# A change to a kernel

A Trainium2 kernel in Tile. Each change is traced through the code before it is run; then its result is given, and at the end why.

## The inputs

From the reference program:

~~~python
D_MODEL = 2048
BATCH = 1
SEQ = 1024
DEPTH = 1
CTX_LEN = 256
GRID_W = 64
MIX_WIDTH = D_MODEL
M_WIDTH = MIX_WIDTH // 2
R_WIDTH = MIX_WIDTH - M_WIDTH
M_HEADS = 4
M_DV = M_WIDTH // M_HEADS
M_DQK = M_DV // 2
M_QK = M_HEADS * M_DQK
M_CHUNK = 64
R_BLOCKS = 16
R_BLOCK = R_WIDTH // R_BLOCKS
CONV_W = 4
CONV_PAD = (1, 2)
LRU_C = 8.0
EPS = 1e-6
IN_SIZES = (M_QK, M_QK, M_WIDTH, M_WIDTH, M_WIDTH, 4 * M_HEADS, R_WIDTH, R_WIDTH)
IN_WIDTH = sum(IN_SIZES)
IN_SPLITS = [int(s) for s in np.cumsum(IN_SIZES)[:-1]]
kernel_name = 'hymba_mlstm_rglru_prefix_dit'
_first_inputs = setup_inputs
_narrow_inputs = setup_inputs
~~~

## The kernel

This version passes the check below. Parts that the changes do not touch are left out, as marked.

~~~python
import heapq
from contextlib import ExitStack, nullcontext
import concourse.bass as bass
import concourse.tile as tile
from concourse import mybir
from concourse._compat import with_exitstack
from concourse.masks import make_identity
F32 = mybir.dt.float32
F32R = mybir.dt.float32r
AX = mybir.AxisListType
AF = mybir.ActivationFunctionType
ALU = mybir.AluOpType
MUL, ADD, SUB, MAX, MIN = ALU.mult, ALU.add, ALU.subtract, ALU.max, ALU.min
PSUM = bass.MemoryType.PSUM
DRAM = bass.MemoryType.DRAM
D = 2048
KT = D // 128
SEQ = 1024
CTX = 256
GW = 64
GR = SEQ // GW
NH = 4
NCX = SEQ // 128
NCC = CTX // 128
EPS = 1e-6
O_Q, O_K, O_V, O_O, O_Z, O_G, O_XR, O_ZR = 0, 512, 1024, 2048, 3072, 4096, 4112, 5136
KSC = 128.0 ** -0.5
TINY = 2.0 ** -100
NRG = 8
T512 = 0.23
NRAW, NPC, SRG = 2, 3, 11
YB, K0, K1 = 2, 4, 10
W1, W2, PA = 1, 3, 0
OSP = 3
GWB = 2
NRS = 6
XCK, CT0, LEAD, FQ = -1, 7, 0, 1
NXR, NXP, GB, YD0, YJ0 = 0, 3, 1, 2, 0
BXR, BXP, BN = 1, 0, 6
P = dict(split=100, dma=100, mm=0, evac=0, cgates=0, chead=0, xgates=10, qk=80, scan=0, ctxrg=0, xrg=0, gt=0, y=30, fill=0, A=0, mv=0, hx=0)
T256 = 0.09
T257 = 0.434
def hp(tc, offset):
    return tc.high_priority(offset) if offset else nullcontext()
class Clock:
    def __init__(self, tc):
        self.tc = tc
        self.t = 0.0
        self.heap = []
        self.n = 0
        self.busy = False
    def spawn(self, gen, delay=0.0, pri=0):
        self.n += 1
        heapq.heappush(self.heap, (self.t + delay, self.n, gen, pri))
    def _step(self):
        w, _, gen, pri = heapq.heappop(self.heap)
        self.t = max(self.t, w)
        self.busy = True
        try:
# ... lines 60 to 67 left out
    def pe(self, dt):
        self.t += dt
    def tick(self, dt):
        end = self.t + dt
        while self.heap and self.heap[0][0] <= end:
            t0 = self.t
            self._step()
            end += max(0.0, self.t - max(t0, min(end, self.t)))
        self.t = max(self.t, end)
    def until(self, cond):
        n = 0
        while not cond():
            assert self.heap, "nothing left to run"
            self._step()
            n += 1
            assert n < 200000, "no progress"
    def drain(self):
        while self.heap:
            self._step()
class Slots:
    def __init__(self, clk, pool, tag, n, shape, dtype=F32):
        self.clk, self.pool, self.tag, self.n, self.shape, self.dt = clk, pool, tag, n, shape, dtype
        self.live = 0
        self.k = 0
    def now(self, shape=None, dtype=None):
        assert self.live < self.n, self.tag
        self.live += 1
        self.k += 1
        return self.pool.tile(shape or self.shape, dtype or self.dt, tag=self.tag, bufs=self.n,
                              name=f"{self.tag}_{self.k}")
    def main(self, shape=None, dtype=None):
        self.clk.until(lambda: self.live < self.n)
        return self.now(shape, dtype)
    def get(self, shape=None, dtype=None):
        while self.live >= self.n:
            yield 0.5
        return self.now(shape, dtype)
    def free(self, k=1):
        self.live -= k
class Ring:
    def __init__(self, tc, pool, nraw, npc, raw_el, pc_el):
        self.tc, self.nc, self.pool = tc, tc.nc, pool
        self.nraw, self.npc, self.raw_el, self.pc_el = nraw, npc, raw_el, pc_el
        self.raws = []
        self.pieces = []
        self.dest = {}
        self.raw_t = {}
        self.pc_t = {}
        self.nd = 0
        self.ns = 0
        self.x = None
        self.pri = 0
    def add(self, n, cols, loads, per, dest=None):
        r = len(self.raws)
        self.raws.append((n, cols, loads))
        ids = []
        for k0 in range(0, n, per):
            ids.append(len(self.pieces))
            self.pieces.append((r, k0, min(per, n - k0), cols))
            if dest:
                self.dest[len(self.pieces) - 1] = dest[k0 // per]
        return ids
    def widen(self, pool, nraw, npc, raw_el, pc_el):
        self.x = (pool, self.nd, nraw, self.ns, npc, raw_el, pc_el)
        for _ in range(nraw):
            self._dma()
    def _room(self, tag, i, dtype):
        n, el = (self.nraw, self.raw_el) if tag == "raw" else (self.npc, self.pc_el)
        pool, name = self.pool, f"{tag}{i}"
        if self.x:
            raw = tag == "raw"
            i0, nx, elx = self.x[1:3] + self.x[5:6] if raw else self.x[3:5] + self.x[6:7]
            if (i - i0) % (n + nx) >= n:
                pool, n, el, tag = self.x[0], nx, elx, tag + "x"
        return pool.tile([128, el], dtype, tag=tag, bufs=n, name=name)
# ... lines 143 to 146 left out
        n, cols, loads = self.raws[r]
# ... lines 148 to 150 left out
        for c0, src in loads:
# ... lines 152 to 156 left out
    def start(self):
        for _ in range(self.nraw):
            self._dma()
# ... lines 160 to 163 left out
        r, k0, n, cols = self.pieces[p]
        assert n * cols <= self.pc_el
        src = self.raw_t[r][:, k0:k0 + n, :]
# ... lines 167 to 170 left out
        hi, lo = hl
# ... lines 172 to 179 left out
    def flush(self):
        while self.ns < len(self.pieces):
            self._split()
    def get(self, p):
        if p - 1 not in self.dest:
            self.pc_t.pop(p - 1, None)
        while self.ns < min(p + self.npc + (self.x[4] if self.x else 0), len(self.pieces)):
            self._split()
        return self.pc_t[p]
@with_exitstack
def tile_hymba(ctx: ExitStack, tc: tile.TileContext, x, c, cx, c_ctx, w_mod, b_mod, norm_g, w_in, b_gate,
               conv_qk_w, conv_qk_b, m_norm_g, conv_r_w, conv_r_b, w_rg, b_rg, lru_lambda, w_out, final_g, out):
    nc = tc.nc
    PE, DVE, ACT, POOL, SP = nc.tensor, nc.vector, nc.scalar, nc.gpsimd, nc.sync
# ... lines 194 to 197 left out
    wmod_k = w_mod.rearrange("(k p) n -> p k n", p=128)
    wout_k = w_out.rearrange("(k p) n -> p k n", p=128)
    clk = Clock(tc)
    def lpool(name, **kw):
        return tc.tile_pool(name=name, bufs=1, reuse_waits="tile", **kw)
    const = ctx.enter_context(tc.tile_pool(name="const", bufs=1))
    dram = ctx.enter_context(tc.tile_pool(name="scr", bufs=1, space=DRAM))
    mmp = ctx.enter_context(tc.tile_pool(name="mmp", bufs=2, space=PSUM))
    mxp = ctx.enter_context(tc.tile_pool(name="mxp", bufs=4, space=PSUM))
    hxp = ctx.enter_context(tc.tile_pool(name="hx", bufs=1))
    ringp = ctx.enter_context(tc.tile_pool(name="ring", bufs=1))
    yD = dram.tile([16, 128, SEQ], F32, name="yD")
    niD = dram.tile([2, 8, SEQ], F32, name="niD")
    nicD = dram.tile([2, 8, NCC], F32, name="nicD")
    cstD = dram.tile([8, 128, 257], F32, name="cstD")
    gtD = dram.tile([1, D], F32, name="gtD")
    pre = dram.tile([2, 128, SEQ], F32, name="preD")
    xrcD = dram.tile([NRG, 128, CTX], F32, name="xrcD")
    mm_n = [0]
    def mm_tile():
        mm_n[0] += 1
        return mmp.tile([128, 1024], F32, tag="mm", name=f"mm{mm_n[0]}")
    def mx_tile():
        mm_n[0] += 1
        return mxp.tile([128, 512], F32, tag="mx", name=f"mx{mm_n[0]}")
    ident = const.tile([128, 128], F32, name="ident")
    make_identity(nc, ident)
    ones = const.tile([128, 128], F32, name="ones")
    tri = [const.tile([128, 128], F32, name=f"tri{d}") for d in range(2)]
    msk = [const.tile([128, 128], F32, name=f"msk{d}") for d in range(2)]
    POOL.memset(ones, 1.0)
    for d, (st, cm) in enumerate(((1, -1), (-1, 1))):
        POOL.affine_select(out=tri[d], in_=ones, pattern=[[st, 128]], compare_op=ALU.is_ge, fill=0.0,
                           base=0, channel_multiplier=cm)
        POOL.tensor_scalar(out=msk[d], in0=tri[d], scalar1=-1.0, scalar2=1e30, op0=ADD, op1=MUL)
    eps = const.tile([128, 1], F32, name="eps")
    tiny = const.tile([128, 1], F32, name="tiny")
    DVE.memset(eps, EPS)
    DVE.memset(tiny, TINY)
    sel = const.tile([128, 2], F32, name="sel")
    DVE.tensor_tensor(out=sel, in0=ident[:, 0:2], in1=ident[:, 32:34], op=ADD)
    DVE.tensor_tensor(out=sel, in0=sel, in1=ident[:, 64:66], op=ADD)
    DVE.tensor_tensor(out=sel, in0=sel, in1=ident[:, 96:98], op=ADD)
    cols = const.tile([128, 184], F32, name="cols")
    silc = const.tile([128, 16], F32, name="silc")
    bgate = const.tile([128, 16], F32, name="bgate")
    b1sc = const.tile([128, 16], F32, name="b1sc")
    negS = const.tile([128, 16], F32, name="negS")
    hafS = const.tile([128, 16], F32, name="hafS")
    rini = const.tile([128, 16], F32, name="rini")
    m0 = const.tile([64, 1], F32, name="m0")
    cG, cSH, cSC, cQW, cQB, cRW, cRB, cBR, cLM, cMG = 0, 16, 32, 48, 80, 88, 120, 128, 160, 176
    def col(base, i):
        return cols[:, base + i:base + i + 1]
    hxh = {}
    ring = Ring(tc, ringp, NRAW, NPC, 1088, 544)
    hcp = tc.tile_pool(name="hc", bufs=1, side="right")
    hcs = hcp.__enter__()
    hch = hcs.tile([128, KT, CTX], F32R, name="hch")
    pap = lpool("pa", side="right")
    pa = pap.__enter__()
    def win(k0, n, c0, w):
        return win_k[:, k0:k0 + n, c0:c0 + w]
# ... lines 261 to 263 left out
    def add_ct(key, c0):
        pcs[key] = sum([ring.add(8, 128, [(0, win(k, 8, c0, 128))], 4) for k in range(0, 16, 8)], [])
    def add_v(key, h, gates):
        if gates:
            pcs[key] = sum([ring.add(4, 272, [(0, win(k, 4, O_V + h * 256, 256)), (256, win(k, 4, O_G, 16))], 2)
                            for k in range(0, 16, 4)], [])
        else:
            pcs[key] = sum([ring.add(4, 256, [(0, win(k, 4, O_V + h * 256, 256))], 2)
                            for k in range(0, 16, 4)], [])
# ... lines 273 to 288 left out
    RG_ORDER = [0, 1, 2, 3, 4, 5, 6, 7]
# ... lines 290 to 292 left out
    KORD = list(range(8)) + [8 + i for i in RG_ORDER]
    for hf in range(2):
        for db in range(4):
            pcs["out", hf, db] = []
    def add_out(hf, db, j):
        n = 2 if j + 1 < KT and KORD[j + 1] == KORD[j] + 1 else 1
        dest = None
        if (hf, db) == (1, 3):
            def mk(jj):
                return lambda: [t[jj][:, 0:512].rearrange("p (a b) -> p a b", a=1) for t in (hxh, hxl)]
            dest = [mk(jj) for jj in range(j, j + n)]
        pcs["out", hf, db] += ring.add(
            n, 512, [(0, wout_k[:, KORD[j]:KORD[j] + n, db * 512:(db + 1) * 512])], 1, dest)
        return j + n
    for hf in range(2):
        extra, turn = 0, 0
        for db in range(4 - hf):
            j = 0
            while j < KT:
                j = add_out(hf, db, j)
                turn += 1
                if hf and turn % OSP == 0 and extra < KT:
                    extra = add_out(1, 3, extra)
        while hf and extra < KT:
            extra = add_out(1, 3, extra)
    hxl, hcl, X, Xc = {}, {}, {}, {}
    for k in range(KT):
        X[k] = hxp.tile([128, NCX, 128], F32, tag="xl", bufs=KT, name=f"X{k}")
        SP.dma_start(out=X[k], in_=x[:, k * 128:(k + 1) * 128].rearrange("(a p) c -> p a c", p=128))
    rowt = pa.tile([128, 512], F32, tag="ft", bufs=1, name="rowt")
    rows_c, sgc = rowt[0:32, 0:128], rowt[0:32, 384:512]
    rows1, rows2 = rowt[:, 128:256], rowt[:, 256:384]
    ACT.dma_start(out=rows_c[0:16, :], in_=c.rearrange("o (k p) -> (o k) p", p=128))
    ACT.dma_start(out=rows_c[16:32, :], in_=c_ctx.rearrange("(k p) -> k p", p=128))
    NWM = 4
    wm_t = {}
    wm_n = {"next": 0, "pa": 0, "xh": 0, "hx": 0}
    def wm_fill(limit=4 * KT):
        while wm_n["next"] < min(limit, 4 * KT):
            n = wm_n["next"]
            if wm_n["pa"] < NWM:
                pool, tag, bufs = pa, "wm", NWM
            elif wm_n["xh"] + wm_n["hx"] < KT - 1 and wm_n["hx"] < KT - 2:
                pool, tag, bufs = hxp, "xh", KT
            else:
                return
            where = "pa" if tag == "wm" else "xh"
            wm_n[where] += 1
            wm_n["next"] += 1
            k, q = n // 4, n % 4
            t = pool.tile([128, 4, 256], F32, tag=tag, bufs=bufs, name=f"wm{k}_{q}")
            for s, base in ((0, D), (1, 0)):
                SP.dma_start(out=t[:, :, s * 128:(s + 1) * 128],
                             in_=wmod_k[:, 4 * q:4 * q + 4, base + k * 128:base + (k + 1) * 128])
            wm_t[k, q] = (t, where)
    wm_fill(4)
    silP = pa.tile([128, KT, 32], F32, name="silP")
    POOL.memset(silP, 0.0)
    act(out=sgc, in_=rows_c, func=AF.Sigmoid)
    DVE.tensor_tensor(out=sgc, in0=sgc, in1=rows_c, op=MUL)
    pt = mx_tile()
    PE.transpose(out=pt[:, 0:32], in_=sgc, identity=ident[0:32, 0:32])
    DVE.tensor_copy(out=silc, in_=pt[:, 0:16])
    DVE.tensor_copy(out=silP[:, :, 0], in_=pt[:, 0:16])
    DVE.tensor_copy(out=silP[:, :, 1], in_=pt[:, 16:32])
    pm_t = {}
    wm_n["go"] = False
    def mv_piece(k, q):
        if k >= KT:
            return
        if q == 0:
            pm_t[k] = mx_tile()
        w, where = wm_t.pop((k, q))
        with hp(tc, P['mv']):
            for j in range(4):
                PE.matmul(out=pm_t[k][32 * j:32 * j + 32, 0:256], lhsT=silP[:, 4 * q + j, :], rhs=w[:, j, :],
                          start=(q == 0), stop=(q == 3), tile_position=(0, 32 * j))
        wm_n[where] -= 1
        if wm_n["go"]:
            wm_fill()
    ssa = pa.tile([128, KT, 4], F32, name="ssa")
    pm_s = {}
    def mv_copy(k):
        if k < KT:
            pm_s[k] = pa.tile([128, 256], F32, tag="pmS", bufs=1, name=f"pmS{k}")
            act(out=pm_s[k], in_=pm_t[k][:, 0:256], func=AF.Copy)
    def mv_fin(k):
        if k not in pm_s:
            return
        pm, pmS = pm_t.pop(k), pm_s.pop(k)
        for i in range(2):
            PE.transpose(out=pm[:, 256 + 128 * i:384 + 128 * i], in_=pmS[:, 128 * i:128 * i + 128], identity=ident)
        DVE.tensor_reduce(out=ssa[:, k, :], in_=pm[:, 256:512].rearrange("p (i g s) -> p i s g", g=4, s=32)[:, :, 0:2, :],
                          axis=AX.X, op=ADD)
        DVE.tensor_scalar(out=ssa[:, k, 0:2], in0=ssa[:, k, 0:2], scalar1=b1sc[:, k:k + 1], scalar2=col(cG, k),
                          op0=ADD, op1=MUL)
        DVE.tensor_scalar(out=ssa[:, k, 2:4], in0=ssa[:, k, 2:4], scalar1=col(cSH, k), scalar2=None, op0=ADD)
# ... lines 390 to 398 left out
    ACT.dma_start(out=bgate, in_=b_gate.broadcast_to([128, 16]))
    pt = mx_tile()
    PE.transpose(out=pt[:, 0:128], in_=rows1, identity=ident)
    PE.transpose(out=pt[:, 128:184], in_=rows2[0:56, :], identity=ident[0:56, 0:56])
    DVE.tensor_copy(out=cols, in_=pt[:, 0:184])
    DVE.tensor_scalar(out=b1sc, in0=cols[:, cSC:cSC + 16], scalar1=1.0, scalar2=None, op0=ADD)
    for q in range(4):
        mv_piece(0, q)
    mv_copy(0)
    mv_fin(0)
    def load_ctx():
        for kc in range(KT):
            Xc[kc] = hcs.tile([128, NCC, 128], F32, tag="cl", bufs=KT, name=f"Xc{kc}")
            SP.dma_start(out=Xc[kc], in_=cx[:, kc * 128:(kc + 1) * 128].rearrange("(a p) c -> p a c", p=128))
    wm_fill(4 * W1)
    ring.start()
    wm_fill(4 * W2)
    if XCK < 0:
        load_ctx()
    wm_n["go"] = True
    wm_fill()
    mv_n = [4]
    def mv_some(n, limit):
        for _ in range(n):
            i = mv_n[0]
            if i >= min(4 * KT, 4 * limit):
                return
            mv_piece(i // 4, i % 4)
            mv_n[0] += 1
            if i % 4 == 3:
                mv_copy(i // 4)
            if i % 4 == FQ and i >= 4:
                mv_fin(i // 4 - 1)
    def mv_need(k):
        mv_some(max(0, 4 * k + 4 - mv_n[0]), KT)
        if k in pm_s:
            mv_fin(k)
    def log1p_exp_neg(z, den, t, t2):
        DVE.tensor_scalar(out=den, in0=z, scalar1=2.0, scalar2=None, op0=ADD)
        DVE.reciprocal(out=den, in_=den)
        DVE.tensor_tensor(out=t, in0=z, in1=den, op=MUL)
        DVE.tensor_tensor(out=t2, in0=t, in1=t, op=MUL)
        DVE.tensor_scalar(out=den, in0=t2, scalar1=1.0 / 17, scalar2=None, op0=MUL)
        for k in (15, 13, 11, 9, 7, 5, 3):
            DVE.scalar_tensor_tensor(out=den, in0=den, scalar=1.0 / k, in1=t2, op0=ADD, op1=MUL)
        DVE.scalar_tensor_tensor(out=t, in0=den, scalar=1.0, in1=t, op0=ADD, op1=MUL)
        return t
    lam = cols[:, cLM:cLM + 16]
    spw = pa.tile([128, 4, 16], F32, name="spw")
    sp_z = spw[:, 0, :]
    DVE.scalar_tensor_tensor(out=sp_z, in0=lam, scalar=-1.0, in1=lam, op0=MUL, op1=MAX)
    act(out=sp_z, in_=sp_z, func=AF.Exp, scale=-1.0)
    spt = log1p_exp_neg(sp_z, spw[:, 1, :], spw[:, 2, :], spw[:, 3, :])
    DVE.tensor_scalar(out=hafS, in0=lam, scalar1=-1.0, scalar2=0.0, op0=MUL, op1=MAX)
    DVE.scalar_tensor_tensor(out=hafS, in0=spt, scalar=2.0, in1=hafS, op0=MUL, op1=ADD)
    DVE.tensor_scalar(out=negS, in0=hafS, scalar1=-8.0, scalar2=None, op0=MUL)
    DVE.tensor_scalar(out=hafS, in0=hafS, scalar1=4.0, scalar2=None, op0=MUL)
    def row_norms(T, n, tag, tile_fn, width, r):
        ssp = pa.tile([128, n, KT], F32, name=tag + "p")
        w = n * 128
        per = width // w
        for k in range(KT):
            if k % per == 0:
                sq = tile_fn()
            o = (k % per) * w
            act(out=sq[:, o:o + w], in_=T[k].rearrange("p a c -> p (a c)"), func=AF.Square)
            if k % per == per - 1:
                DVE.tensor_reduce(out=ssp[:, :, k - per + 1:k + 1].rearrange("p a k -> p k a"),
                                  in_=sq.rearrange("p (k a c) -> p k a c", a=n, c=128), axis=AX.X, op=ADD)
                yield
        DVE.tensor_reduce(out=r, in_=ssp, axis=AX.X, op=ADD)
        act(out=r, in_=r, func=AF.Sqrt, scale=1.0 / D, bias=eps)
        DVE.reciprocal(out=r, in_=r)
    rx = pa.tile([128, NCX], F32, name="rx")
    rc = pa.tile([128, NCC], F32, name="rc")
    for _ in row_norms(X, NCX, "nx", mm_tile, 1024, rx):
        pass
    rc_gen = row_norms(Xc, NCC, "nc", mx_tile, 512, rc)
    def scale_rows(T, r, k, n):
        if k < KT:
            POOL.tensor_tensor(out=T[k], in0=T[k], in1=r.unsqueeze(2).to_broadcast([128, n, 128]), op=MUL)
    acc = [mm_tile() for _ in range(2)]
    def main_a(k, q):
        if k < 0:
            return
        hi, lo = wA[k]
        for hf in range(2):
            m = q // 2
            ts = slice(512 * hf, 512 * hf + 512)
            cs = slice(128 * m, 128 * m + 128)
            o = acc[m][:, ts]
            if q % 2 == 0:
                PE.matmul(out=o, lhsT=hi[:, cs], rhs=hxh[k][:, ts], start=(k == 0), stop=False)
                PE.matmul(out=o, lhsT=hi[:, cs], rhs=hxl[k][:, ts], start=False, stop=False)
            else:
                PE.matmul(out=o, lhsT=lo[:, cs], rhs=hxh[k][:, ts], start=False, stop=(k == KT - 1))
    wA = {}
    ctx_k = 0
    def to_hx(k, src, s, oh, ol, w, v):
        ft = pa.tile([128, 512], F32, tag="ft", bufs=1, name=f"ft{mm_n[0]}_{s}")[:, 0:w]
        with hp(tc, P['hx']):
            act(out=oh, in_=v(src), func=AF.Identity, scale=ssa[:, k, s:s + 1], bias=ssa[:, k, 2 + s:3 + s])
            DVE.tensor_scalar(out=v(ft), in0=v(src), scalar1=ssa[:, k, s:s + 1], scalar2=ssa[:, k, 2 + s:3 + s],
                              op0=MUL, op1=ADD)
            DVE.tensor_tensor(out=ol, in0=v(ft), in1=oh.bitcast(F32), op=SUB)
    for eng, o in ((DVE, slice(0, 4)), (POOL, slice(4, 8))):
        eng.tensor_tensor(out=X[0][:, o, :], in0=X[0][:, o, :],
                          in1=rx[:, o].unsqueeze(2).to_broadcast([128, 4, 128]), op=MUL)
    scale_rows(X, rx, 1, NCX)
    mv_some(4 * LEAD, KT)
    for k in range(KT + 1):
        ring.pri = k >= PA
        if k == XCK:
            load_ctx()
        if k < KT:
            scale_rows(X, rx, k + 2, NCX)
            for hf in range(2):
                xt = mx_tile()
                for tt in range(4):
                    PE.transpose(out=xt[:, tt * 128:(tt + 1) * 128], in_=X[k][:, 4 * hf + tt, :], identity=ident)
                if hf == 0:
                    hxl[k] = hxp.tile([128, SEQ], F32R, tag="xl", bufs=KT, name=f"hxl{k}")
                    hxh[k] = hxp.tile([128, SEQ], F32R, tag="xh", bufs=KT, name=f"hxh{k}")
                    wm_n["hx"] += 1
                    xt0 = xt
            mv_need(k)
            for hf in range(2):
                oh = hxh[k].rearrange("p (w r) -> p r w", r=GR)[:, 8 * hf:8 * hf + 8, :]
                ol = hxl[k].rearrange("p (w r) -> p r w", r=GR)[:, 8 * hf:8 * hf + 8, :]
                to_hx(k, xt0 if hf == 0 else xt, 0, oh, ol, 512, lambda a: a.rearrange("p (r w) -> p r w", w=GW))
        if CT0 - 4 <= k < CT0:
            for _ in range(2 + (k == CT0 - 1)):
                next(rc_gen, None)
        if k == CT0 - 1:
            for kc in range(3):
                scale_rows(Xc, rc, kc, NCC)
        while CT0 <= k and ctx_k < min(k + 1, KT, 2 * (k - CT0) + 2):
            kc = ctx_k
            scale_rows(Xc, rc, kc + 3, NCC)
            pc = mx_tile()
            for tt in range(NCC):
                PE.transpose(out=pc[:, tt * 128:(tt + 1) * 128], in_=Xc[kc][:, tt, :], identity=ident)
            hcl[kc] = hcs.tile([128, CTX], F32R, tag="cl", bufs=KT, name=f"hcl{kc}")
            to_hx(kc, pc[:, 0:CTX], 1, hch[:, kc, :], hcl[kc][:, :], CTX, lambda a: a)
            ctx_k += 1
        for q in range(4):
            if 0 <= k - 1 < KT:
                main_a(k - 1, q)
            mv_some(1, k + 2 + LEAD)
        if k < KT and k % 2 == 0:
            hi, lo = ring.get(pcs["A"][k // 2])
            for j in range(2):
                wA[k + j] = (hi[:, j, :], lo[:, j, :])
    def j2r(ap):
        return ap.rearrange("p (r w) -> p w r", w=GW)
    def jv(ap):
        return ap.rearrange("p (w r) -> p w r", r=GR)
    st = pa.tile([128, SEQ], F32, tag="wm", bufs=NWM, name="stx")
    act(out=j2r(st), in_=jv(acc[0]), func=AF.Copy)
    ACT.dma_start(out=pre[0], in_=st)
    st = pa.tile([128, SEQ], F32, tag="wm", bufs=NWM, name="stz")
    st2 = pa.tile([128, SEQ], F32, tag="wm", bufs=NWM, name="stz2")
    act(out=st, in_=acc[1], func=AF.Sigmoid)
    DVE.tensor_tensor(out=j2r(st2), in0=jv(acc[1]), in1=jv(st), op=MUL)
    ACT.dma_start(out=pre[1], in_=st2)
    pap.__exit__(None, None, None)
    def conv(xp, cv, T, wb, bb, ct):
        POOL.tensor_scalar(out=cv, in0=xp[:, 0:T], scalar1=col(wb, ct), scalar2=col(bb, ct), op0=MUL, op1=ADD)
        for i in range(1, 4):
            DVE.scalar_tensor_tensor(out=cv, in0=xp[:, i:i + T], scalar=col(wb, 8 * i + ct), in1=cv,
                                     op0=MUL, op1=ADD)
    def pads(xp, T):
        POOL.memset(xp[:, 0:1], 0.0)
        POOL.memset(xp[:, T + 1:T + 3], 0.0)
    def gates_prep(S, small, G, nch, first, outp):
        T = nch * 128
# ... lines 575 to 578 left out
        def t3(t):
            return t.rearrange("p (a h) -> p a h", h=4)
        w1 = yield from S.get([128, 2, n2, 32])
        w2 = yield from S.get([128, 2, n2, 32])
        LF, IG, BB = w1[:, 0], w1[:, 1], w2[:, 0]
        zw = w2[:, 1].rearrange("p a b -> p (a b)")[:, 0:n2 * 16].rearrange("p (a b) -> p a b", a=4)
        z = zw[:, 0, :]
        DVE.scalar_tensor_tensor(out=t3(z), in0=fg, scalar=-1.0, in1=fg, op0=MUL, op1=MAX)
        act(out=z, in_=z, func=AF.Exp, scale=-1.0)
        t = log1p_exp_neg(z, zw[:, 1, :], zw[:, 2, :], zw[:, 3, :])
        DVE.tensor_scalar(out=t3(z), in0=fg, scalar1=0.0, scalar2=None, op0=MIN)
        for q in (LF, IG, BB):
            POOL.memset(q, 0.0)
        DVE.scalar_tensor_tensor(out=LF[:, :, 0:4], in0=t3(t), scalar=-2.0, in1=t3(z), op0=MUL, op1=ADD)
        DVE.tensor_copy(out=IG[:, :, 0:4], in_=ig)
# ... lines 594 to 603 left out
        AC = outp.tile([128, n2, 4], F32, name=nm + "AC")
        DVE.tensor_tensor(out=AC, in0=ig, in1=BB[:, :, 0:4], op=SUB)
        rows = []
        for q in (LF, IG, BB):
            yield 1.0
            R = yield from S.get([64, T])
# ... lines 610 to 630 left out
        DVE.tensor_tensor(out=bR, in0=bR, in1=mR, op=SUB)
        ms = outp.tile([64, nch], F32, name=nm + "ms")
# ... lines 633 to 647 left out
        DVE.tensor_tensor(out=gR.rearrange("p (c t) -> p c t", t=128),
                          in0=bR.rearrange("p (c t) -> p c t", t=128),
                          in1=ms.unsqueeze(2).to_broadcast([64, nch, 128]), op=ADD)
# ... lines 651 to 654 left out
    CS = Slots(clk, cm, "c", 9, [128, 260])
# ... lines 656 to 659 left out
    Gc = cm.tile([128, NCC, 16], F32, name="Gc")
    def load_wrg(t, i):
        for g in range(2):
            src = w_rg[0][:, :, 2 * i + g, :, :].rearrange("d g i j -> i (d g) j")
            SP.dma_start(out=t[64 * g:64 * g + 64, :, 64 * g:64 * g + 64], in_=src)
    def ctx_gates():
        AC, nR, gR, mR = yield from gates_prep(CS, cm, Gc, NCC, True, cm)
        for d in range(2):
# ... lines 668 to 671 left out
            for q, R in ((0, nR), (1, gR)):
                cmp_t = cm.tile([64, NCC], F32, name=f"ce{d}{q}")
# ... lines 674 to 677 left out
        ne = cm.tile([128, 2, 8, NCC], F32, name="ne")
        SP.dma_start(out=ne.rearrange("p q a c -> p (q a c)"),
                     in_=nicD.rearrange("q a c -> (q a c)").unsqueeze(0).broadcast_to([128, 16 * NCC]))
        yield 3.0
        ws = cm.tile([128, 2, 4, NCC], F32, name="ws")
# ... lines 683 to 689 left out
    def ctx_head(h, xp):
# ... lines 691 to 696 left out
        DVE.scalar_tensor_tensor(out=cv[:, 0:CTX], in0=cv[:, 0:CTX], scalar=KSC, in1=sg[:, 0:CTX], op0=MUL, op1=MUL)
# ... lines 698 to 716 left out
        V = cvt[h]
# ... lines 718 to 730 left out
    def rg_gen(S, T, i, xp, W, gate_mm, zs, done, taken=None):
# ... lines 732 to 797 left out
    def ctx_rg_all():
        xm, RS = env["xm"], env["RS"]
        W = xm.tile([128, 4, 128], F32, name="cwb")
        POOL.memset(W, 0.0)
        def gate_mm(xc):
            def f(ps, dg, ts):
                PE.matmul(out=ps, lhsT=W[:, dg, :], rhs=xc[:, ts], start=True, stop=True)
                clk.pe(0.43)
            yield 3.0
            return f
# ... lines 808 to 815 left out
        xflag["rgctx"] = True
    def prods(o, kt, k, kstart, kend, hi, lo, act_h, act_l, first=True):
        PE.matmul(out=o, lhsT=hi, rhs=act_h, start=(kstart and first), stop=False, skip_group_check=True)
        PE.matmul(out=o, lhsT=hi, rhs=act_l, start=False, stop=False, skip_group_check=True)
        PE.matmul(out=o, lhsT=lo, rhs=act_h, start=False, stop=kend, skip_group_check=True)
    def pieces(key):
        k = 0
        for p in pcs[key]:
            hi, lo = ring.get(p)
            for j in range(ring.pieces[p][2]):
                yield k, hi[:, j, :], lo[:, j, :]
                k += 1
    for h in range(NH):
        ps = mm_tile()
        w = 272 if h == 0 else 256
        for k, hi, lo in pieces(("cv", h)):
# ... lines 832 to 840 left out
        V = cm.tile([128, NCC, 257], F32, tag="V", bufs=2, name=f"cV{h}")
# ... lines 842 to 850 left out
        for k, hi, lo in pieces(("ck", h)):
            prods(ps[:, 0:CTX], None, k, k == 0, k == KT - 1, hi, lo, hch[:, k, :], hcl[k][:, :])
            clk.tick(3 * T256)
        xp = CS.main()
# ... lines 855 to 861 left out
        for k, hi, lo in pieces(("cr", i)):
            prods(ps[:, 0:CTX], None, k, k == 0, k == KT - 1, hi, lo, hch[:, k, :], hcl[k][:, :])
            clk.tick(3 * T256)
        xp = CS.main()
# ... lines 866 to 871 left out
    def open_x():
        clk.drain()
        cmp_.__exit__(None, None, None)
        hcp.__exit__(None, None, None)
        env["xmp"] = lpool("xm", side="right")
        xm = env["xm"] = env["xmp"].__enter__()
        env["S"] = Slots(clk, xm, "s", 7, [128, 1028])
        env["RS"] = Slots(clk, xm, "r", NRS, [128, 260])
        env["G"] = xm.tile([128, NCX, 16], F32, name="Gx")
    def x_gates():
# ... lines 882 to 888 left out
        EM = xm.tile([128, 2 * NCX, 4], F32, name="EM")
# ... lines 890 to 897 left out
    def qk_gen(h, xp, isk):
        S = env["S"]
# ... lines 900 to 907 left out
        DVE.scalar_tensor_tensor(out=c_, in0=c_, scalar=KSC if isk else 1.0, in1=sg[:, 0:SEQ], op0=MUL, op1=MUL)
        S.free()
        xflag["k" if isk else "q", h] = c_
    def scan_gen(h):
# ... lines 912 to 914 left out
        AC, EM = xflag["AC"], xflag["EM"]
        q, k, V = xflag["q", h], xflag["k", h], xflag["V", h]
        H = []
# ... lines 918 to 920 left out
        C = []
        for d in range(2):
            t = xm.tile([128, 257], F32, tag="C", bufs=4, name=f"C{h}_{d}")
            SP.dma_start(out=t, in_=cstD[4 * d + h])
            C.append(t)
        def ni_load(i):
            r = []
            for d in range(2):
                cc = i if d == 0 else NCX - 1 - i
                t = xm.tile([128, 2, 128], F32, tag="NI", bufs=4, name=f"NI{h}_{i}_{d}")
                SP.dma_start(out=t, in_=niD[:, 4 * d + h, cc * 128:(cc + 1) * 128].unsqueeze(0)
                             .broadcast_to([128, 2, 128]))
                r.append(t)
            return r
        def s5(nm):
            return xm.tile([128, 128], F32, tag="s5", bufs=8, name=nm)
# ... lines 937 to 940 left out
        sv = xm.tile([128, NCX // 2, 2, 128], F32, tag="sv", bufs=1, name=f"sv{h}")
        for i in range(NCX):
# ... lines 943 to 975 left out
            for d in range(2):
# ... lines 977 to 983 left out
                if i < NCX - 1:
# ... lines 985 to 987 left out
                    t = xm.tile([128, 257], F32, tag="C", bufs=4, name=f"C{h}_{i}_{d}")
                    DVE.scalar_tensor_tensor(out=t, in0=C[d], scalar=ni[d][:, 1, e:e + 1], in1=kv, op0=MUL, op1=ADD)
                    C[d] = t
                dn = xm.tile([128, 2], F32, tag="dn", bufs=4, name=f"dn{h}_{i}_{d}")
# ... lines 992 to 1004 left out
        ss = xm.tile([128, NCX], F32, tag="hss", bufs=2, name=f"hss{h}")
# ... lines 1006 to 1012 left out
        DVE.reciprocal(out=ss, in_=ss)
# ... lines 1014 to 1016 left out
        Y = []
# ... lines 1018 to 1043 left out
        for k, hi, lo in pieces(key):
# ... lines 1045 to 1084 left out
        for k, hi, lo in pieces(("xv", h)):
# ... lines 1086 to 1100 left out
    for h in range(NH):
# ... lines 1102 to 1105 left out
        S = env["S"]
# ... lines 1107 to 1135 left out
    S = Slots(clk, rg, "s", SRG, [128, 1028])
    wrg = [rg.tile([128, 4, 128], F32, name=f"xwb{i}") for i in range(1)]
    POOL.memset(wrg[0], 0.0)
    lock = [0]
    def x_rg(i, xp, zs):
        W = wrg[0]
# ... lines 1142 to 1148 left out
        DVE.tensor_tensor(out=hl[:, 1, :], in0=W.rearrange("p a b -> p (a b)"), in1=hl[:, 0, :].bitcast(F32), op=SUB)
# ... lines 1150 to 1155 left out
            def f(ps, dg, ts):
                cs = slice(dg * 128, dg * 128 + 128)
                PE.matmul(out=ps, lhsT=hl[:, 0, cs], rhs=xs[:, ts], start=True, stop=False)
                PE.matmul(out=ps, lhsT=hl[:, 0, cs], rhs=xl[:, ts], start=False, stop=False)
                PE.matmul(out=ps, lhsT=hl[:, 1, cs], rhs=xs[:, ts], start=False, stop=True)
                clk.pe(3 * T512)
            return f
        def done():
            xflag["y", 8 + i] = True
        yield from rg_gen(S, SEQ, i, xp, None, gate_mm, zs, done, lambda: lock.__setitem__(0, 0))
    def gt_gen():
        for db in range(4):
            a = rg.tile([128, 512], F32, tag="ga", bufs=1, name=f"ga{db}")
            for k in range(KT):
                t = rg.tile([128, 512], F32, tag="gw", bufs=YB, name=f"gw{db}_{k}")
# ... lines 1171 to 1176 left out
            br = rg.tile([1, 512], F32, tag="gb", bufs=1, name=f"gb{db}")
# ... lines 1178 to 1188 left out
    xp = S.main()
    pads(xp, SEQ)
    SP.dma_start(out=xp[:, 1:SEQ + 1], in_=pre[0])
    zs = S.main()
    SP.dma_start(out=zs[:, 0:SEQ], in_=pre[1])
# ... lines 1194 to 1197 left out
    def y_load(hf, pool, bufs):
        done, ts = ysp[hf]
        while len(ts) < bufs and done + len(ts) < KT - 1 and ("y", KORD[done + len(ts)]) in xflag:
            j = done + len(ts)
            t = pool.tile([128, 512], F32, tag="gw", bufs=bufs, name=f"yst{hf}_{j}")
            POOL.dma_start(out=t, in_=yD[KORD[j]][:, 512 * hf:512 * hf + 512])
            ts.append(t)
    def y_split(n, hf, pool, bufs):
        for _ in range(n):
            j, ts = ysp[hf]
# ... lines 1208 to 1222 left out
        xp = S.main()
# ... lines 1224 to 1235 left out
    def out_tiles(db):
        if db % 2:
            return [mx_tile() for _ in range(4)]
        two = [mm_tile() for _ in range(2)]
        return [two[j // 2][:, 512 * (j % 2):512 * (j % 2) + 512] for j in range(4)]
    def out_unit(hf, db, hook):
        pst = out_tiles(db)
        for j, hi, lo in pieces(("out", hf, db)):
            hook(j)
            for jt in range(4):
                sl = slice((4 * hf + jt) * 128, (4 * hf + jt + 1) * 128)
                with hp(tc, P['mm']):
                    PE.matmul(out=pst[jt], lhsT=hxh[j][:, sl], rhs=hi, start=(j == 0), stop=False)
                    PE.matmul(out=pst[jt], lhsT=hxh[j][:, sl], rhs=lo, start=False, stop=False)
                    PE.matmul(out=pst[jt], lhsT=hxl[j][:, sl], rhs=hi, start=False, stop=(j == KT - 1))
            clk.tick(12 * T512)
        return pst
# ... lines 1253 to 1260 left out
    def vecs(hf, db):
        ds_ = slice(db * 512, (db + 1) * 512)
        for nm, src in (("gt", gtD), ("fg", final_g.unsqueeze(0))):
            t = op.tile([128, 512], F32, tag=nm, bufs=GB, name=f"{nm}{hf}_{db}")
            SP.dma_start(out=t, in_=src[:, ds_].broadcast_to([128, 512]))
            vec[nm] = t
    def xp_load(hf, db, jt):
        tt = 4 * hf + jt
        t = op.tile([128, 512], F32, tag="xpc", bufs=1, name=f"xpc{tt}_{db}")
        SP.dma_start(out=t, in_=x[tt * 128:(tt + 1) * 128, db * 512:(db + 1) * 512])
        xpc[tt, db] = t
    def evac(hf, db, jt, ps, gt, fg, alt):
        tt = 4 * hf + jt
        ds_ = slice(db * 512, (db + 1) * 512)
        if db == 0:
            res[tt] = op.tile([128, D], F32, tag="res", bufs=4, name=f"res{tt}")
            fst[tt] = op.tile([128, 8], F32, tag="fs", bufs=8, name=f"fs{tt}")
        r = res[tt][:, ds_]
        with hp(tc, P['evac']):
            DVE.tensor_tensor(out=r, in0=ps, in1=gt, op=MUL)
            (DVE if alt else POOL).tensor_tensor(out=r, in0=r, in1=xpc.pop((tt, db)), op=ADD)
            act(out=ps, in_=r, func=AF.Square, accum_out=fst[tt][:, db:db + 1])
            (DVE if alt else POOL).tensor_tensor(out=r, in0=r, in1=fg, op=MUL)
    def finish(tt, split):
        f = fst[tt]
        DVE.tensor_reduce(out=f[:, 4:5], in_=f[:, 0:4], axis=AX.X, op=ADD)
        act(out=f[:, 5:6], in_=f[:, 4:5], func=AF.Sqrt, scale=1.0 / D, bias=eps)
        DVE.reciprocal(out=f[:, 6:7], in_=f[:, 5:6])
        rs = slice(tt * 128, (tt + 1) * 128)
        h1 = D // 2
        act(out=res[tt][:, 0:h1], in_=res[tt][:, 0:h1], func=AF.Copy, scale=f[:, 6:7])
        ACT.dma_start(out=out[rs, 0:h1], in_=res[tt][:, 0:h1])
        DVE.tensor_scalar(out=res[tt][:, h1:D], in0=res[tt][:, h1:D], scalar1=f[:, 6:7], scalar2=None, op0=MUL)
        SP.dma_start(out=out[rs, h1:D], in_=res[tt][:, h1:D])
    pend = None
    for hf in range(2):
# ... lines 1297 to 1338 left out
_INS = ["x", "c", "ctx", "c_ctx", "w_mod", "b_mod", "norm_g", "w_in", "b_gate", "conv_qk_w", "conv_qk_b",
        "m_norm_g", "conv_r_w", "conv_r_b", "w_rg", "b_rg", "lru_lambda", "w_out", "final_g"]
_OUTS = [((1, 1024, 2048), "float32")]
def kernel(**inputs):
# ... lines 1343 to 1349 left out
    for name in _INS:
        a = _np.ascontiguousarray(inputs[name])
        arrays[f"in_{name}_dram"] = a
        args.append(nc.dram_tensor(f"in_{name}_dram", a.shape, _mybir.dt.from_np(a.dtype), kind="ExternalInput").ap())
    for i, (shape, dtype) in enumerate(_OUTS):
        dt = _mybir.dt.from_np(_np.dtype(dtype))
        args.append(nc.dram_tensor(f"out_{i}_dram", shape, dt, kind="ExternalOutput").ap())
# ... lines 1357 to 1361 left out
~~~

## The check

Each version is built for the chip and then run in the instruction-level simulator with its race detector on. The run must end, and the outputs must be finite and agree with the reference within bounds. A version can fail by a data race, a semaphore race, a deadlock, NaN or inf, wrong values, a read of memory that it has not written, or a refusal by the build. The simulator fills memory that was never written with NaN and refuses most reads of bytes that still belong to an earlier tile. Tile gives a tile its slot at its first write; tiles of one tag take their slots in the order in which the code first writes them, while other ready work may be reordered; a deadlock over slots is found when the kernel is built. The race detector takes semaphore waits and drains, with what follows from them, as order. Queue order serves between TensorE's matmuls and transposes, except in the row-tile case below; on another engine it does not order a compute instruction's write after an earlier compute instruction's read, whatever the distance. It also counts as data races, when nothing orders them, two engines on one PSUM bank and 32-partition quadrant, reads included; two matmuls from different row tiles of one tiling mode into one bank and quadrant; and two Pool instructions in which different Q7 cores both read or both write the same 16 partitions, the cores being counted from each operand's start partition. A wait on an engine's compute instruction covers its earlier compute instructions. Most reads of SBUF or PSUM bytes last written under another tensor's name are refused, padding included.

## Change 1, to the kernel above

~~~diff
--- before.py
+++ after.py
@@ -15,6 +15,7 @@
 DRAM = bass.MemoryType.DRAM
 D = 2048
 KT = D // 128
+KP = KT // 2
 SEQ = 1024
 CTX = 256
 GW = 64
@@ -30,11 +31,11 @@
 T512 = 0.23
 NRAW, NPC, SRG = 2, 3, 11
 YB, K0, K1 = 2, 4, 10
-W1, W2, PA = 1, 3, 0
+PA = 0
 OSP = 3
 GWB = 2
 NRS = 6
-XCK, CT0, LEAD, FQ = -1, 7, 0, 1
+CT0 = 7
 NXR, NXP, GB, YD0, YJ0 = 0, 3, 1, 2, 0
 BXR, BXP, BN = 1, 0, 6
 P = dict(split=100, dma=100, mm=0, evac=0, cgates=0, chead=0, xgates=10, qk=80, scan=0, ctxrg=0, xrg=0, gt=0, y=30, fill=0, A=0, mv=0, hx=0)
@@ -316,15 +317,16 @@
         while hf and extra < KT:
             extra = add_out(1, 3, extra)
     hxl, hcl, X, Xc = {}, {}, {}, {}
-    for k in range(KT):
-        X[k] = hxp.tile([128, NCX, 128], F32, tag="xl", bufs=KT, name=f"X{k}")
-        SP.dma_start(out=X[k], in_=x[:, k * 128:(k + 1) * 128].rearrange("(a p) c -> p a c", p=128))
-    rowt = pa.tile([128, 512], F32, tag="ft", bufs=1, name="rowt")
+    for j in range(KP):
+        pool, tag, bufs = (hxp, "xl", KP) if j < KP - 1 else (pa, "xp", 1)
+        X[j] = pool.tile([128, NCX, 256], F32, tag=tag, bufs=bufs, name=f"X{j}")
+        SP.dma_start(out=X[j], in_=x[:, j * 256:(j + 1) * 256].rearrange("(a p) c -> p a c", p=128))
+    rowt = pa.tile([128, 512], F32, tag="ft", bufs=2, name="rowt")
     rows_c, sgc = rowt[0:32, 0:128], rowt[0:32, 384:512]
     rows1, rows2 = rowt[:, 128:256], rowt[:, 256:384]
     ACT.dma_start(out=rows_c[0:16, :], in_=c.rearrange("o (k p) -> (o k) p", p=128))
     ACT.dma_start(out=rows_c[16:32, :], in_=c_ctx.rearrange("(k p) -> k p", p=128))
-    NWM = 4
+    NWM = 1
     wm_t = {}
     wm_n = {"next": 0, "pa": 0, "xh": 0, "hx": 0}
     def wm_fill(limit=4 * KT):
@@ -339,13 +341,13 @@
             where = "pa" if tag == "wm" else "xh"
             wm_n[where] += 1
             wm_n["next"] += 1
-            k, q = n // 4, n % 4
-            t = pool.tile([128, 4, 256], F32, tag=tag, bufs=bufs, name=f"wm{k}_{q}")
+            t = pool.tile([128, 2, 512], F32, tag=tag, bufs=bufs, name=f"wm{n}")
+            j, e = n // 8, n % 8
             for s, base in ((0, D), (1, 0)):
-                SP.dma_start(out=t[:, :, s * 128:(s + 1) * 128],
-                             in_=wmod_k[:, 4 * q:4 * q + 4, base + k * 128:base + (k + 1) * 128])
-            wm_t[k, q] = (t, where)
-    wm_fill(4)
+                SP.dma_start(out=t[:, :, s * 256:(s + 1) * 256],
+                             in_=wmod_k[:, 2 * e:2 * e + 2, base + j * 256:base + (j + 1) * 256])
+            wm_t[n] = (t, where)
+    wm_fill(8)
     silP = pa.tile([128, KT, 32], F32, name="silP")
     POOL.memset(silP, 0.0)
     act(out=sgc, in_=rows_c, func=AF.Sigmoid)
@@ -357,36 +359,40 @@
     DVE.tensor_copy(out=silP[:, :, 1], in_=pt[:, 16:32])
     pm_t = {}
     wm_n["go"] = False
-    def mv_piece(k, q):
-        if k >= KT:
-            return
-        if q == 0:
-            pm_t[k] = mx_tile()
-        w, where = wm_t.pop((k, q))
+    def mv_piece(n):
+        j, e = n // 8, n % 8
+        if e == 0:
+            pm_t[j] = mx_tile()
+        w, where = wm_t.pop(n)
         with hp(tc, P['mv']):
-            for j in range(4):
-                PE.matmul(out=pm_t[k][32 * j:32 * j + 32, 0:256], lhsT=silP[:, 4 * q + j, :], rhs=w[:, j, :],
-                          start=(q == 0), stop=(q == 3), tile_position=(0, 32 * j))
+            for b in range(2):
+                g = 32 * ((2 * e + b) % 4)
+                PE.matmul(out=pm_t[j][g:g + 32, :], lhsT=silP[:, 2 * e + b, :], rhs=w[:, b, :],
+                          start=(e < 2), stop=(e >= 6), tile_position=(0, g))
         wm_n[where] -= 1
         if wm_n["go"]:
             wm_fill()
     ssa = pa.tile([128, KT, 4], F32, name="ssa")
     pm_s = {}
-    def mv_copy(k):
-        if k < KT:
-            pm_s[k] = pa.tile([128, 256], F32, tag="pmS", bufs=1, name=f"pmS{k}")
-            act(out=pm_s[k], in_=pm_t[k][:, 0:256], func=AF.Copy)
-    def mv_fin(k):
-        if k not in pm_s:
+    def mv_copy(j):
+        pm_s[j] = pa.tile([128, 512], F32, tag="pmS", bufs=1, name=f"pmS{j}")
+        act(out=pm_s[j], in_=pm_t[j], func=AF.Copy)
+    def mv_fin(j):
+        if j not in pm_s:
             return
-        pm, pmS = pm_t.pop(k), pm_s.pop(k)
-        for i in range(2):
-            PE.transpose(out=pm[:, 256 + 128 * i:384 + 128 * i], in_=pmS[:, 128 * i:128 * i + 128], identity=ident)
-        DVE.tensor_reduce(out=ssa[:, k, :], in_=pm[:, 256:512].rearrange("p (i g s) -> p i s g", g=4, s=32)[:, :, 0:2, :],
-                          axis=AX.X, op=ADD)
-        DVE.tensor_scalar(out=ssa[:, k, 0:2], in0=ssa[:, k, 0:2], scalar1=b1sc[:, k:k + 1], scalar2=col(cG, k),
-                          op0=ADD, op1=MUL)
-        DVE.tensor_scalar(out=ssa[:, k, 2:4], in0=ssa[:, k, 2:4], scalar1=col(cSH, k), scalar2=None, op0=ADD)
+        pm, pmS = pm_t.pop(j), pm_s.pop(j)
+        for i in range(4):
+            PE.transpose(out=pm[:, 128 * i:128 * i + 128], in_=pmS[:, 128 * i:128 * i + 128], identity=ident)
+        ks = slice(2 * j, 2 * j + 2)
+        for k in range(2):
+            DVE.tensor_reduce(out=ssa[:, 2 * j + k, :],
+                              in_=pm.rearrange("p (i k g s) -> p k i s g", k=2, g=4, s=32)[:, k, :, 0:2, :],
+                              axis=AX.X, op=ADD)
+        def two(t):
+            return t.unsqueeze(2).to_broadcast([128, 2, 2])
+        DVE.tensor_tensor(out=ssa[:, ks, 0:2], in0=ssa[:, ks, 0:2], in1=two(b1sc[:, ks]), op=ADD)
+        DVE.tensor_tensor(out=ssa[:, ks, 0:2], in0=ssa[:, ks, 0:2], in1=two(cols[:, cG + 2 * j:cG + 2 * j + 2]), op=MUL)
+        DVE.tensor_tensor(out=ssa[:, ks, 2:4], in0=ssa[:, ks, 2:4], in1=two(cols[:, cSH + 2 * j:cSH + 2 * j + 2]), op=ADD)
     ACT.dma_start(out=rows1[0:16, :], in_=norm_g.rearrange("o (k p) -> (o k) p", p=128))
     ACT.dma_start(out=rows1[16:48, :], in_=b_mod[:, 0:2 * D].rearrange("o (k p) -> (o k) p", p=128))
     ACT.dma_start(out=rows1[48:80, :], in_=conv_qk_w[0].rearrange("i (k p) -> (i k) p", p=128))
@@ -402,37 +408,33 @@
     PE.transpose(out=pt[:, 128:184], in_=rows2[0:56, :], identity=ident[0:56, 0:56])
     DVE.tensor_copy(out=cols, in_=pt[:, 0:184])
     DVE.tensor_scalar(out=b1sc, in0=cols[:, cSC:cSC + 16], scalar1=1.0, scalar2=None, op0=ADD)
-    for q in range(4):
-        mv_piece(0, q)
+    for n in range(8):
+        mv_piece(n)
     mv_copy(0)
     mv_fin(0)
     def load_ctx():
         for kc in range(KT):
             Xc[kc] = hcs.tile([128, NCC, 128], F32, tag="cl", bufs=KT, name=f"Xc{kc}")
             SP.dma_start(out=Xc[kc], in_=cx[:, kc * 128:(kc + 1) * 128].rearrange("(a p) c -> p a c", p=128))
-    wm_fill(4 * W1)
+    wm_fill(8)
     ring.start()
-    wm_fill(4 * W2)
-    if XCK < 0:
-        load_ctx()
+    wm_fill(16)
+    load_ctx()
     wm_n["go"] = True
     wm_fill()
-    mv_n = [4]
+    mv_n = [8]
     def mv_some(n, limit):
         for _ in range(n):
             i = mv_n[0]
-            if i >= min(4 * KT, 4 * limit):
+            if i >= min(4 * KT, 8 * limit):
                 return
-            mv_piece(i // 4, i % 4)
+            mv_piece(i)
             mv_n[0] += 1
-            if i % 4 == 3:
-                mv_copy(i // 4)
-            if i % 4 == FQ and i >= 4:
-                mv_fin(i // 4 - 1)
-    def mv_need(k):
-        mv_some(max(0, 4 * k + 4 - mv_n[0]), KT)
-        if k in pm_s:
-            mv_fin(k)
+            if i % 8 == 7:
+                mv_copy(i // 8)
+    def mv_need(j):
+        mv_some(max(0, 8 * j + 8 - mv_n[0]), KP)
+        mv_fin(j)
     def log1p_exp_neg(z, den, t, t2):
         DVE.tensor_scalar(out=den, in0=z, scalar1=2.0, scalar2=None, op0=ADD)
         DVE.reciprocal(out=den, in_=den)
@@ -453,30 +455,31 @@
     DVE.scalar_tensor_tensor(out=hafS, in0=spt, scalar=2.0, in1=hafS, op0=MUL, op1=ADD)
     DVE.tensor_scalar(out=negS, in0=hafS, scalar1=-8.0, scalar2=None, op0=MUL)
     DVE.tensor_scalar(out=hafS, in0=hafS, scalar1=4.0, scalar2=None, op0=MUL)
-    def row_norms(T, n, tag, tile_fn, width, r):
-        ssp = pa.tile([128, n, KT], F32, name=tag + "p")
-        w = n * 128
-        per = width // w
-        for k in range(KT):
-            if k % per == 0:
+    def row_norms(T, nt, n, c, tag, tile_fn, width, r):
+        rows = min(n, width // c)
+        tiles = max(1, width // (n * c))
+        ssp = pa.tile([128, n, nt], F32, name=tag + "p")
+        for j in range(0, nt, tiles):
+            for a0 in range(0, n, rows):
                 sq = tile_fn()
-            o = (k % per) * w
-            act(out=sq[:, o:o + w], in_=T[k].rearrange("p a c -> p (a c)"), func=AF.Square)
-            if k % per == per - 1:
-                DVE.tensor_reduce(out=ssp[:, :, k - per + 1:k + 1].rearrange("p a k -> p k a"),
-                                  in_=sq.rearrange("p (k a c) -> p k a c", a=n, c=128), axis=AX.X, op=ADD)
+                for u in range(tiles):
+                    w = rows * c
+                    act(out=sq[:, u * w:(u + 1) * w], in_=T[j + u][:, a0:a0 + rows, :].rearrange("p a c -> p (a c)"),
+                        func=AF.Square)
+                DVE.tensor_reduce(out=ssp[:, a0:a0 + rows, j:j + tiles].rearrange("p a k -> p k a"),
+                                  in_=sq.rearrange("p (k a c) -> p k a c", a=rows, c=c), axis=AX.X, op=ADD)
                 yield
         DVE.tensor_reduce(out=r, in_=ssp, axis=AX.X, op=ADD)
         act(out=r, in_=r, func=AF.Sqrt, scale=1.0 / D, bias=eps)
         DVE.reciprocal(out=r, in_=r)
     rx = pa.tile([128, NCX], F32, name="rx")
     rc = pa.tile([128, NCC], F32, name="rc")
-    for _ in row_norms(X, NCX, "nx", mm_tile, 1024, rx):
+    for _ in row_norms(X, KP, NCX, 256, "nx", mm_tile, 1024, rx):
         pass
-    rc_gen = row_norms(Xc, NCC, "nc", mx_tile, 512, rc)
-    def scale_rows(T, r, k, n):
-        if k < KT:
-            POOL.tensor_tensor(out=T[k], in0=T[k], in1=r.unsqueeze(2).to_broadcast([128, n, 128]), op=MUL)
+    rc_gen = row_norms(Xc, KT, NCC, 128, "nc", mx_tile, 512, rc)
+    def scale_rows(T, r, k, n, c=128):
+        if k in T:
+            POOL.tensor_tensor(out=T[k], in0=T[k], in1=r.unsqueeze(2).to_broadcast([128, n, c]), op=MUL)
     acc = [mm_tile() for _ in range(2)]
     def main_a(k, q):
         if k < 0:
@@ -494,38 +497,40 @@
                 PE.matmul(out=o, lhsT=lo[:, cs], rhs=hxh[k][:, ts], start=False, stop=(k == KT - 1))
     wA = {}
     ctx_k = 0
-    def to_hx(k, src, s, oh, ol, w, v):
-        ft = pa.tile([128, 512], F32, tag="ft", bufs=1, name=f"ft{mm_n[0]}_{s}")[:, 0:w]
+    def to_hx(k, src, s, oh, ol, w, v, vf):
+        ft = pa.tile([128, 512], F32, tag="ft", bufs=2, name=f"ft{mm_n[0]}_{s}")[:, 0:w]
         with hp(tc, P['hx']):
             act(out=oh, in_=v(src), func=AF.Identity, scale=ssa[:, k, s:s + 1], bias=ssa[:, k, 2 + s:3 + s])
-            DVE.tensor_scalar(out=v(ft), in0=v(src), scalar1=ssa[:, k, s:s + 1], scalar2=ssa[:, k, 2 + s:3 + s],
+            DVE.tensor_scalar(out=vf(ft), in0=v(src), scalar1=ssa[:, k, s:s + 1], scalar2=ssa[:, k, 2 + s:3 + s],
                               op0=MUL, op1=ADD)
-            DVE.tensor_tensor(out=ol, in0=v(ft), in1=oh.bitcast(F32), op=SUB)
+            DVE.tensor_tensor(out=ol, in0=vf(ft), in1=oh.bitcast(F32), op=SUB)
     for eng, o in ((DVE, slice(0, 4)), (POOL, slice(4, 8))):
         eng.tensor_tensor(out=X[0][:, o, :], in0=X[0][:, o, :],
-                          in1=rx[:, o].unsqueeze(2).to_broadcast([128, 4, 128]), op=MUL)
-    scale_rows(X, rx, 1, NCX)
-    mv_some(4 * LEAD, KT)
+                          in1=rx[:, o].unsqueeze(2).to_broadcast([128, 4, 256]), op=MUL)
+    MV = ((2, 2, 1, 1), (1, 1, 0, 0))
     for k in range(KT + 1):
+        j = k // 2
         ring.pri = k >= PA
-        if k == XCK:
-            load_ctx()
         if k < KT:
-            scale_rows(X, rx, k + 2, NCX)
+            if k % 2 == 0:
+                scale_rows(X, rx, j + 1, NCX, 256)
+            xt = []
             for hf in range(2):
-                xt = mx_tile()
+                xt.append(mx_tile())
                 for tt in range(4):
-                    PE.transpose(out=xt[:, tt * 128:(tt + 1) * 128], in_=X[k][:, 4 * hf + tt, :], identity=ident)
-                if hf == 0:
-                    hxl[k] = hxp.tile([128, SEQ], F32R, tag="xl", bufs=KT, name=f"hxl{k}")
-                    hxh[k] = hxp.tile([128, SEQ], F32R, tag="xh", bufs=KT, name=f"hxh{k}")
-                    wm_n["hx"] += 1
-                    xt0 = xt
-            mv_need(k)
+                    PE.transpose(out=xt[hf][:, tt * 128:(tt + 1) * 128],
+                                 in_=X[j][:, 4 * hf + tt, 128 * (k % 2):128 * (k % 2) + 128], identity=ident)
+            if k % 2 == 0:
+                hl2 = hxp.tile([128, 2, SEQ], F32R, tag="xl", bufs=KP, name=f"hxl{j}")
+            hxl[k] = hl2[:, k % 2, :]
+            hxh[k] = hxp.tile([128, SEQ], F32R, tag="xh", bufs=KT, name=f"hxh{k}")
+            wm_n["hx"] += 1
+            mv_need(j)
             for hf in range(2):
-                oh = hxh[k].rearrange("p (w r) -> p r w", r=GR)[:, 8 * hf:8 * hf + 8, :]
-                ol = hxl[k].rearrange("p (w r) -> p r w", r=GR)[:, 8 * hf:8 * hf + 8, :]
-                to_hx(k, xt0 if hf == 0 else xt, 0, oh, ol, 512, lambda a: a.rearrange("p (r w) -> p r w", w=GW))
+                oh = hxh[k].rearrange("p (w r) -> p w r", r=GR)[:, :, 8 * hf:8 * hf + 8]
+                ol = hxl[k].rearrange("p (w r) -> p w r", r=GR)[:, :, 8 * hf:8 * hf + 8]
+                to_hx(k, xt[hf], 0, oh, ol, 512, lambda a: a.rearrange("p (r w) -> p w r", w=GW),
+                      lambda a: a.rearrange("p (w r) -> p w r", w=GW))
         if CT0 - 4 <= k < CT0:
             for _ in range(2 + (k == CT0 - 1)):
                 next(rc_gen, None)
@@ -539,16 +544,18 @@
             for tt in range(NCC):
                 PE.transpose(out=pc[:, tt * 128:(tt + 1) * 128], in_=Xc[kc][:, tt, :], identity=ident)
             hcl[kc] = hcs.tile([128, CTX], F32R, tag="cl", bufs=KT, name=f"hcl{kc}")
-            to_hx(kc, pc[:, 0:CTX], 1, hch[:, kc, :], hcl[kc][:, :], CTX, lambda a: a)
+            to_hx(kc, pc[:, 0:CTX], 1, hch[:, kc, :], hcl[kc][:, :], CTX, lambda a: a, lambda a: a)
             ctx_k += 1
         for q in range(4):
             if 0 <= k - 1 < KT:
                 main_a(k - 1, q)
-            mv_some(1, k + 2 + LEAD)
+            mv_some(MV[k % 2][q], j + 2)
+            if k % 2 and q == 2:
+                mv_fin(j + 1)
         if k < KT and k % 2 == 0:
             hi, lo = ring.get(pcs["A"][k // 2])
-            for j in range(2):
-                wA[k + j] = (hi[:, j, :], lo[:, j, :])
+            for i in range(2):
+                wA[k + i] = (hi[:, i, :], lo[:, i, :])
     def j2r(ap):
         return ap.rearrange("p (r w) -> p w r", w=GW)
     def jv(ap):
@@ -556,8 +563,8 @@
     st = pa.tile([128, SEQ], F32, tag="wm", bufs=NWM, name="stx")
     act(out=j2r(st), in_=jv(acc[0]), func=AF.Copy)
     ACT.dma_start(out=pre[0], in_=st)
-    st = pa.tile([128, SEQ], F32, tag="wm", bufs=NWM, name="stz")
-    st2 = pa.tile([128, SEQ], F32, tag="wm", bufs=NWM, name="stz2")
+    stz = pa.tile([128, 2, SEQ], F32, tag="xp", bufs=1, name="stz")
+    st, st2 = stz[:, 0, :], stz[:, 1, :]
     act(out=st, in_=acc[1], func=AF.Sigmoid)
     DVE.tensor_tensor(out=j2r(st2), in0=jv(acc[1]), in1=jv(st), op=MUL)
     ACT.dma_start(out=pre[1], in_=st2)
~~~

### Trace

1. The diff, hunk by hunk.
 - Constants: `KP = 8` added; W1, W2, XCK, LEAD, FQ removed.
 - X loads: eight [128,8,256] tiles, seven under "xl" (`bufs=KP`) and one under "xp" in pa. "ft" goes from 1 to 2 slots, `NWM` from 4 to 1.
 - `wm_fill`: tiles become [128,2,512], keyed by n = 0..63.
 - `mv_piece`/`mv_copy`/`mv_fin`: one mx bank carries two k; pmS is [128,512]; ssa is built with tensor_tensor.
 - First fills, `mv_some`, `mv_need`: counts of 8 per j.
 - `row_norms`, `scale_rows`: new shapes.
 - `to_hx`: extra view `vf`, with w before r.
 - Main loop: hl2 [128,2,SEQ] under "xl"; `MV` schedule; `mv_fin(j + 1)`.
 - Tail: stz under "xp".

2. Space. "xl" was 16 × 4 KiB and is now 8 × 8 KiB: 64 KiB both times. In pa, wm goes 16→4 KiB, xp adds 8, ft 2→4, pmS 1→2, nxp 512→256 B. That is 19.5 before against 18.25 KiB after, so pa shrinks.

3. Slots of "xl". X0..X6 hold seven of eight; hl2 of j=0 takes the eighth at k=0. hl2 of j=1 is first written in `to_hx` at k=2. Is a slot free? X0 is last read by the transposes of k=1, earlier in the code. In general hl2 j needs X[j-1], last read at k=2j-1; hl2 of j=7 needs X6, last read at k=13, before its first write at k=14. X7 lives in "xp" until k=15; stz follows after the loop. Every holder's last use precedes the taker, so no cycle forms.

4. Slots of "xh" (16) and "wm" (1). First `wm_fill(8)`: one pa, seven xh. Pieces 0..7 run with `wm_n["go"]` false, returning both counts to 0. `wm_fill(8)` then does nothing as next is 8; `wm_fill(16)` gives one pa and seven xh; the open `wm_fill()` raises xh to 15 (next = 24). At k=0 hxh0 makes 16: it fits exactly. Pieces then free slots, and refilling needs the sum below 15, so the sum returns to 15. Could it still be 16 when the next hxh comes? An odd k runs only two pieces, one possibly from pa, which leaves the sum unchanged; the other lowers it to 15. Two pa pieces cannot be adjacent while several xh tiles are queued between them.

5. The late end of that prefetch. Could `wm_t.pop(n)` miss? After k=11, mv_n is 56, hx is 12, xh at most 3 and pa 1: next is 60. At k=12 hx=13; six pieces are used, and after one unreplaced piece each use refills, `hx < KT - 2` being 13 < 14. Tiles 60..63 are thus loaded by the end of k=12. k=13 (hx=14) uses 62 and 63; with xh at most 2, the sum is at most 16. All 64 are consumed, and the "wm" slot is free for stx.

6. Piece arithmetic. n gives j = n//8, e = n%8. The DMA fills `t[:, b, s*256:...]` from wmod row block 2e+b, matching `lhsT=silP[:, 2 * e + b, :]`. g for e=0 is 0, 32; for e=1 it is 64, 96; `start=(e < 2)` opens each quadrant once, e=6 and 7 close each once. Output is 512 fp32, one bank. The Trainium skill's PSUM page makes the zero region a bank by the quadrants written, so starting quadrant 32 leaves quadrant 0's group alone. The tiles differ in column position, row position 0 throughout, so the row-tile conflict does not arise.

7. `mv_fin`. Columns of pmS are s·256 + kk·128 + p, so transpose i covers (s, kk) = (i//2, i%2). The result is at pm[:, i·128 + g·32 + row]. The view `"p (i k g s) -> p k i s g"` has outer i = s and k = kk; rows 0:2 are c and c_ctx; summing over g gives [128,2,2] into ssa's four entries: scale x, scale ctx, shift x, shift ctx. `to_hx` reads `s` and `2 + s`: agreed. All 32 rows per quadrant were written, the zero columns of silP included, so the full-bank copy reads nothing unwritten. Transposes overwrite pm after the ACT copy reads it; Tile tracks that. The three tensor_tensor ops give (sum + b1sc)·G and sum + SH, with [128,2]→[128,2,2] broadcasts: the old formula.

8. Schedule of `mv_fin`. Even k consumes 2+2+1+1 = 6, odd k 1+1: eight per j. mv_n is 8 at k=0 and 16 after k=1; the limit 8(j+2) is 16. The copy of j+1 falls at q=1 of odd k, and `k % 2 and q == 2` finishes it, before `mv_need(j+1)` at the next k. pmS's single slot is freed before the next copy. At k=15 `mv_fin(8)` returns because 8 is not in pm_s. In mx, pm plus xt[0], xt[1] make three of four; pc and sq come after the xt tiles are read. No shortage.

9. `row_norms`. For X: rows = min(8, 4) = 4, tiles = max(1, 0) = 1; a0 = 0, 4 fill all 64 entries of each partition in ssp; sq is [1,4,256] and its output view [1,4]. For ctx: rows 2, tiles 2, w 256; eight yields. The loop calls next 2+2+2+3 = 9 times: eight yields and the ending that writes rc, before Xc is scaled at k=6. The order holds.

10. Scaling. X0 is scaled in two halves of [128,4,256]; X1 at k=0, X[j+1] at each even k, X8 filtered by `if k in T`. Each is scaled once, after its squares and before its transposes. Xc has keys 0..15, so the new guard equals the old bound.

11. Token order. xt[hf] column r·64 + w holds r = 8hf..8hf+7. `v` yields [128,64,8]; `oh` is `(w r)` sliced on r, [128,64,8]; ft is written and read through the same `vf`. Shapes and elements pair up. For ctx both views are identity. The lambdas are used at once. All DVE inputs start at partition 0, so the Vector page's quadrant hazard has no opening.

12. Later users of hxl. `hl2[:, k % 2, :]` is a [128,1024] view, and `hxl[j][:, sl]` and the `mk` lambda slice it as they would a tile; its bytes keep the name hxl{j}. y_split's body is partly left out and is not judged. No printed line still uses a removed constant. The tile stz has its first half written by ACT and read by DVE, its second half written by DVE and stored: one name, disjoint halves.

13. Weighing. No fault was met. The riskiest new access is the shared "xh"/"wm" rotation with `NWM = 1`, closed by `wm_n["xh"] + wm_n["hx"] < KT - 1` and the count in step 5; next comes hl2 taking X's slot, closed by transposes at k=2j-1. The forecast is that the version passes.

Verdict before the run: it passes the check (chance of passing: 87 in 100).

### Result

The version passed the check. It also gave the right result on a Trainium2 chip.

## Why change 1 passed

A near version was refused by the build:

~~~text
ValueError: Not enough space for pool "pa" with 22.9375 kb per partition, max_allocated=0 in MemoryType.SB. There was 22.375 kb per partition left
  Pool allocated at kernel.py:259
  line 1365, in kernel: tile_hymba(tc, *args)
~~~

From that version to this one:

~~~diff
--- before.py
+++ after.py
@@ -322,10 +322,10 @@
         X[j] = pool.tile([128, NCX, 256], F32, tag=tag, bufs=bufs, name=f"X{j}")
         SP.dma_start(out=X[j], in_=x[:, j * 256:(j + 1) * 256].rearrange("(a p) c -> p a c", p=128))
-    rowt = pa.tile([128, 512], F32, tag="ft", bufs=1, name="rowt")
+    rowt = pa.tile([128, 512], F32, tag="ft", bufs=2, name="rowt")
     rows_c, sgc = rowt[0:32, 0:128], rowt[0:32, 384:512]
     rows1, rows2 = rowt[:, 128:256], rowt[:, 256:384]
     ACT.dma_start(out=rows_c[0:16, :], in_=c.rearrange("o (k p) -> (o k) p", p=128))
     ACT.dma_start(out=rows_c[16:32, :], in_=c_ctx.rearrange("(k p) -> k p", p=128))
-    NWM = 2
+    NWM = 1
     wm_t = {}
     wm_n = {"next": 0, "pa": 0, "xh": 0, "hx": 0}
@@ -499,5 +499,5 @@
     ctx_k = 0
     def to_hx(k, src, s, oh, ol, w, v, vf):
-        ft = pa.tile([128, 512], F32, tag="ft", bufs=1, name=f"ft{mm_n[0]}_{s}")[:, 0:w]
+        ft = pa.tile([128, 512], F32, tag="ft", bufs=2, name=f"ft{mm_n[0]}_{s}")[:, 0:w]
         with hp(tc, P['hx']):
             act(out=oh, in_=v(src), func=AF.Identity, scale=ssa[:, k, s:s + 1], bias=ssa[:, k, 2 + s:3 + s])
~~~

The deciding place is space in pool "pa", and two counts decide it: `NWM = 1` and the two `tag="ft"` slots.

Counted from the printed tiles, per partition, the near version held:
- wm 2 × 4 KiB, xp 8, ft 2, pmS 2 and silP 2 KiB, together 22 KiB;
- ssa, spw and "nxp" at 256 bytes each, "ncp" at 128, and rx and rc padded to 32 each, together 960 bytes (0.9375 KiB).

That is 22.9375 KiB, the very figure in the message, against 22.375 KiB left. It was 0.5625 KiB too large.

This version drops one wm slot (−4 KiB) and adds one ft slot (+2 KiB). It needs 20.9375 KiB, with 1.4375 to spare. The kernel before the change needed 22.1875 KiB by the same count, so it fitted by 0.1875.

The "xl" tag stays at 64 KiB (16 × 4, then 8 × 8), so the new 8 KiB X tile under "xp" has to be paid for inside "pa"; the smaller wm ring does that. One wm slot still feeds the loop, because `wm_n["xh"] + wm_n["hx"] < KT - 1` keeps the remaining prefetch tiles in "xh" slots until those slots are needed for hxh.

The deciding rule is in the message: a pool must fit the space left.

The trace in hindsight. Step 2 decided it: its listed tags fall by 1.25 KiB (19.5 to 18.25), the same fall as the full pool, 22.1875 to 20.9375. It summed only the changed tags and did not form the total, but a smaller pool with "xl" unchanged is enough. Steps 3 to 5 close the slot rotation: next reaches 24, then 60 after k=11, and all 64 tiles are used. Step 12 left y_split, partly left out, unjudged; the pass settles that doubt for the simulator, and the right result on the chip settles it there.

To carry over. When a change moves a large tile into a small pool and trades slot counts between tags, add up every tile of that pool, small ones and padding included, against the space left.
